# A change to a kernel

A Trainium2 kernel in raw Bass. Each change is traced through the code before it is run; then its result is given, and at the end why.

## The inputs

From the reference program:

~~~python
D_MODEL = 2048
BATCH = 1
SEQ = 256
DEPTH = 2
N_A_LAYERS = max(DEPTH // 2, 1)
N_B_LAYERS = DEPTH - N_A_LAYERS
SSM_EXPAND = 2
D_INNER = SSM_EXPAND * D_MODEL
SSM_HEAD_DIM = 64
SSM_HEADS = D_INNER // SSM_HEAD_DIM
SSM_GROUPS = 8
D_STATE = 128
D_CONV = 4
CHUNK = 128
GN = SSM_GROUPS * D_STATE
CONV_DIM = D_INNER + 2 * GN
D_IN_PROJ = D_INNER + CONV_DIM + SSM_HEADS
ATT_HEAD_DIM = 64
ATT_HEADS = D_MODEL // ATT_HEAD_DIM
KV_HEADS = 4
Q_PER_KV = ATT_HEADS // KV_HEADS
Q_WIDTH = ATT_HEADS * ATT_HEAD_DIM
KV_WIDTH = KV_HEADS * ATT_HEAD_DIM
WINDOW = 128
ROT_DIM = ATT_HEAD_DIM // 4
ROPE_THETA = 500000.0
ALPHA = (2.0 * DEPTH) ** 0.25
BETA = (8.0 * DEPTH) ** -0.25
EPS = 1e-5
DEPTH_2 = 1
N_MIXERS = 2
GRID_W = 64
NA_HEADS = 16
NA_HEAD_DIM = D_MODEL // NA_HEADS
WIN_H = 8
WIN_W = 16
ML_PROJ_FACTOR = 2
ML_INNER = ML_PROJ_FACTOR * D_MODEL
ML_HEADS = 4
ML_HEAD_DIM = ML_INNER // ML_HEADS
ML_QKV_BLOCK = 4
ML_CONV_K = 4
ML_CHUNK = 64
MLP_HIDDEN = 4 * D_MODEL
def setup_inputs(seed=0):
    out = dict(first_inputs(seed))
    for name, value in second_inputs(seed + 1).items():
        if name != "x":
            out[name + "_2"] = value
    return out
def setup_inputs(seed=0):
    import zlib
    import numpy as np
    out = dict(_drawn_inputs(seed))
    spreads = {}
    factors = {'a_conv_b': 5.252,
     'a_norm_w': 7.383,
     'kv_b': 8.0,
     'b_q_bias': 8.0,
     'b_sinks': 8.0,
     'norm_mix_2': 7.775,
     'norm_mlp_2': 9.415,
     'na_q_gain_2': 8.0,
     'na_k_gain_2': 8.0,
     'na_rel_bias_2': 2.903}
    for name, (base, spread) in spreads.items():
        noise = np.random.default_rng([zlib.crc32(name.encode()), seed]).standard_normal(out[name].shape)
        drawn = base * np.exp(spread * noise) if base else spread * noise
        out[name] = __import__('jax').numpy.asarray(drawn.astype(out[name].dtype))
    for name, factor in factors.items():
        out[name] = (out[name] * factor).astype(out[name].dtype)
    return out
~~~

## The kernel

This version passes the check below. Parts that the changes do not touch are left out, as marked.

~~~python
import numpy as np
import concourse.bass as bass
from concourse import mybir
from concourse.alu_op_type import AluOpType as ALU
from contextlib import ExitStack
F32 = mybir.dt.float32
F32R = mybir.dt.float32r
I32 = mybir.dt.int32
ACT = mybir.ActivationFunctionType
AX = mybir.AxisListType
P = 128
T = 256
D = 2048
GROUPS = 8
ALPHA = 4.0 ** 0.25
EPS = 1e-5
RMS_EPS = 1e-6
NEG = -1e30
SPAN = 40
KEYS = 4 * SPAN
MAGIC = 12582912.0
CST = {"ident": (0, 128), "causal": (128, 384), "swa": (512, 384), "invf": (896, 8)}
CST_N = 904
PAR = {"conv_w": (0, 192), "conv_b": (192, 48), "d": (240, 32), "norm_w": (272, 32), "mix": (304, 16),
       "mlp": (320, 16), "qg": (336, 1), "kg": (337, 1), "dtb": (338, 1), "alog": (339, 1), "g0": (340, 16), "b0": (356, 16),
       "g1": (372, 16), "b1": (388, 16)}
PAR_N = 404
# ... lines 28 to 31 left out
    before = np.where(i[None, :] <= i[:, None], 0.0, NEG)
# ... lines 33 to 42 left out
    def __init__(self, queue, emit, after):
        self.queue, self.emit, self.after = queue, emit, after
        self.needed, self.count, self.hi = False, 0, None
    def point(self):
        return self.queue.sem, self.count
class Landed:
    def __init__(self, sem, count):
        self.sem, self.count = sem, count
    def point(self):
        return self.sem, self.count
def flat(after):
    for x in after:
        if isinstance(x, (list, tuple)):
            yield from flat(x)
        elif x is not None:
            yield x
class Queue:
    def __init__(self, sem):
        self.sem, self.steps = sem, []
    def __call__(self, emit, *after):
        after = list(flat(after))
        for x in after:
            if isinstance(x, Step):
                x.needed = True
        self.steps.append(Step(self, emit, after))
        return self.steps[-1]
    def dma(self, slot, emit, *after):
        slot["count"] += 16
        self(lambda e: emit(e).then_inc(slot["sem"], 16), *after)
        return Landed(slot["sem"], slot["count"])
    def number(self):
        n = 0
        for s in self.steps:
            n += s.needed
            s.count = n
    def issue(self, eng):
        seen = {}
        for s in self.steps:
            for sem, count in (x.point() for x in s.after):
                if seen.get(sem.name, 0) < count:
                    eng.wait_ge(sem, count)
                    seen[sem.name] = count
            i = s.emit(eng)
            if s.needed:
                i.then_inc(self.sem, 1)
class Shelf:
    def __init__(self, items):
        self.free = [(i, ()) for i in items]
    def take(self):
        while not self.free:
            yield
        return self.free.pop(0)
    def give(self, item, *after):
        self.free.append((item, after))
class Turns:
    def __init__(self):
        self.now, self.idle, self.work = 0, 0, []
    def start(self, gen, wait=0):
        self.work.append([self.now + wait, gen])
    def turn(self):
        self.now += 1
        for item in list(self.work):
            if item[0] <= self.now:
                try:
                    item[0] = self.now + (next(item[1]) or 1)
                except StopIteration:
                    self.work.remove(item)
    def ended(self):
        while self.work:
            yield
    def until(self, gen):
        for n in range(10000):
            try:
                next(gen)
            except StopIteration as e:
                return e.value
            self.turn()
        raise RuntimeError("work that waits for itself")
def build(nc, a):
    ctx = ExitStack()
    with ctx:
        def sem(name):
            return ctx.enter_context(nc.semaphore(name))
        def slot(name):
            return {"sem": sem("s_" + name), "count": 0}
        base = -(-nc.sbuf_base // 32) * 32
        size = 212800
        ctx.enter_context(nc.sbuf_tensor("arena", [P, size // 4], F32))
        class Region:
            def __init__(self, at, n):
                self.at, self.end = at, at + n
            def __call__(self, name, shape, dt=F32):
                n = -(-4 * int(np.prod(shape[1:])) // 32) * 32
                t = nc.alloc_sbuf_tensor_at(name, shape, dt, offset=base + self.at, align_bytes=32)
                self.at += n
                assert self.at <= self.end, (name, self.at, self.end)
                return t
        ps = ctx.enter_context(nc.psum_tensor("ps", [P, 8, 512], F32))
        NH, NL = 5, 8
# ... lines 142 to 146 left out
        XT, YT = ring.end, ring.end + 32768
        KEEP = YT + 65536
        RES = KEEP + 6400
        REST = RES + 16384
        RESTN = size - REST
        area = Region(XT, 32768)
# ... lines 153 to 159 left out
        def C(name):
            o, n = CST[name]
            return cst[:, o:o + n]
        def R(name, i=0, rows=P):
            o = PAR[name][0] + i
            return par[0:rows, o:o + 1]
        ident = C("ident")
        PE, S, V, G, SP = (Queue(sem(n)) for n in ("s_pe", "s_act", "s_dve", "s_pool", "s_sp"))
        turns = Turns()
        pairs = Shelf([(0, 1), (2, 3)])
        banks = Shelf([4, 5, 6, 7])
        def act(func, out, x, *after, **kw):
            return S(lambda e: e.activation(out, x, func, **kw), *after)
        def copy(out, x, *after, **kw):
            return act(ACT.Copy, out, x, *after, **kw)
        def tt(op, out, x, y, *after):
            return V(lambda e: e.tensor_tensor(out, x, y, op), *after)
        def ts(out, x, s, op, *after):
            return V(lambda e: e.tensor_scalar(out, x, s, None, op), *after)
        def ts2(out, x, s, op, s2, op2, *after):
            return V(lambda e: e.tensor_scalar(out, x, s, s2, op, op2), *after)
        def stt(out, x, s, op, y, op2, *after):
            return V(lambda e: e.scalar_tensor_tensor(out, x, s, y, op, op2), *after)
        def low(out, x, hi, made_hi, *after):
            q = tt(ALU.subtract, out, x, hi.bitcast(F32), made_hi, *after)
            q.hi = made_hi
            return q
        def mul(out, x, y, *after, start=True, stop=True):
            return PE(lambda e: e.matmul(out, x, y, start=start, stop=stop, skip_group_check=True), *after)
        def flip(out, x, *after):
            eye = ident if x.shape[0] == P else cst[0:x.shape[0], 0:x.shape[0]]
            return PE(lambda e: e.transpose(out, x, eye), *after, l_cst)
        def rsqrt(out, x, t1, t2, *after, rests=0):
            q = ts(t1.bitcast(I32), x.bitcast(I32), 1, ALU.logical_shift_right, *after)
            h = ts(t2, x, -0.5, ALU.mult)
            q = ts2(out.bitcast(I32), t1.bitcast(I32), -1, ALU.mult, 0x5f3759df, ALU.add, q)
            for n in range(3):
                if n < rests:
                    yield
                q = tt(ALU.mult, t1, out, out, q)
                q = tt(ALU.mult, t1, t1, t2, q, h)
                q = stt(out, t1, 1.5, ALU.add, out, ALU.mult, q)
            return q
        s_raw = [slot(f"raw{i}") for i in range(NL)] + [slot("second")]
        slots, landed, high, split, used = [], {}, {}, {}, {}
        def unit(src, first, nk, kind, act, done, apart=None):
            u = {"nk": nk, "kind": kind, "act": act, "done": done, "apart": apart, "left": [3 * nk, 3 * nk]}
            return [(u, j, src, first + j) for j in range(nk // 2)]
        def held_back(units, n):
            a, b = units[:2]
            for part in (a[:-n], b[:-n], a[-n:], b[-n:], *units[2:]):
                slots.extend(part)
        def cuts(i):
            return [slice(0, 512), slice(512, 1024)] if i == 0 else [slice(0, 1024)]
        def fetch(i, part=0):
            _, _, src, n = slots[i]
            c = cuts(i)[part]
            landed[i, part] = SP.dma(s_raw[i % NL if part == 0 else NL], lambda e: e.dma_start(raw[:, i % NL, c], a[src][n, :, c]), used.get(i - NL))
        def top(i, part=0):
            c = cuts(i)[part]
            high[i] = high.get(i, []) + [copy(whi[:, i % NH, c], raw[:, i % NL, c], landed[i, part], used.get(i - NH))]
        def rest_of(i, part=0):
            c = cuts(i)[part]
            split[i] = split.get(i, []) + [low(wlo[:, i % NL, c], raw[:, i % NL, c], whi[:, i % NH, c], high[i][part])]
        def maker(u, k, part, t=None):
            while True:
                q = u["act"](k)[2]
                if isinstance(q, list):
                    q = [x[part] for x in (q if t is None else q[t:t + 1])]
                    if None not in q:
                        return q
                elif q is not None:
                    return q if part else q.hi
                yield
        def place_of(i, k, z, n):
            return z[:, i % n, (k % 2) * 512:(k % 2) * 512 + 512]
        def open_banks(u):
            if "banks" not in u:
                u["banks"], u["free"] = turns.until(pairs.take())
# ... lines 239 to 279 left out
                def some(t, parts, *of):
                    return [(i + m, 2 * (j + m) + h, t, p) for m in of for h in range(2) for p in parts]
# ... lines 282 to 306 left out
        def fetch_x(first, n):
            k = slice(first, first + n)
            l = SP.dma(s_x[first], lambda e: e.dma_start(xraw[:, k, :], a["xt"][:, k, :]))
            h = copy(xhi[:, k, :], xraw[:, k, :], l)
            x0_made[k] = [low(xlo[:, k, :], xraw[:, k, :], xhi[:, k, :], h)] * n
        def x0_act(k):
            return xhi[:, k, :], xlo[:, k, :], x0_made[k]
# ... lines 314 to 337 left out
        scratch = nc.dram_tensor("scratch", [64, T], F32).ap()
        dt_tok = small[:, 0:128].rearrange("p (t h) -> p t h", t=2)
        q_ones = G(lambda e: e.memset(ones[:, :], 1.0))
        had = {}
        def by_tok(ap):
            return ap.rearrange("p (t h) -> p t h", t=2)
        def time_steps():
# ... lines 345 to 351 left out
            for k in range(16):
                mul(ps[:, b, 0:T], wdhl[:, k, :, :].rearrange("p s h -> p (s h)"), xhi[:, k, :], qw, x0_made[k], free, start=k == 0, stop=False)
                q = mul(o, wdhl[:, k, 0, :], xlo[:, k, :], start=False, stop=k == 15)
            x, e1, mx, d, s, s2, p, dt, ct = (z[:, :] for z in d64)
            q = ts(x, o, R("dtb", rows=64), ALU.add, q, l_par)
# ... lines 357 to 377 left out
            for t in range(2):
                flip(ps[:, b, t * 64:t * 64 + 64], dt[:, t * P:t * P + P], q_dt, free)
            q = flip(ps[:, b, P:P + 64], acol[:, :], q_ac)
            qd = V(lambda e, o=by_tok(ps[:, b, 0:P]): e.tensor_copy(dt_tok, o), q)
            qr = V(lambda e, o=ps[:, b, P:P + 64]: e.tensor_copy(arow[:, :], o), q)
# ... lines 383 to 388 left out
            for t in range(2):
                mul(ps[0:64, b, t * P:t * P + P], da_tok[:, t, :], tri, q, free)
                mul(ps[:, b, T + t * 64:T + t * 64 + 64], tri, da_tok[:, t, :])
            q = mul(ps[:, b, T + 128:T + 192], ones[:, :], da_tok[:, 0, :], q_ones)
            qc = V(lambda e, o=ps[0:64, b, 0:T]: e.tensor_copy(ct, o), q)
            had["cum_out"] = G.dma(slot("cum_out"), lambda e: e.dma_start(scratch, ct), qc)
# ... lines 395 to 398 left out
        ORDER = [(g, n) for g in range(GROUPS) for n in ("B", "C", "x0", "x1", "x2", "x3", "z0", "z1", "z2", "z3")]
        ths = Shelf(range(4))
        made, freed = {}, {}
        def place(g, n):
            if n[0] == "z":
                return zs[:, int(n[1]), :]
            if n[0] == "x":
                return xs[g % 2][:, int(n[1]), :]
            return bc[g % 2][:, "BC".index(n), :]
        def taps(g, n):
            blk = 4 * g + int(n[1]) if n[0] == "x" else 32 + 8 * "BC".index(n) + g
            return [cwb[:, blk * 4 + k:blk * 4 + k + 1] for k in range(4)], cwb[:, 192 + blk:193 + blk]
        def in_done(blocks):
            def run(u):
# ... lines 413 to 416 left out
                ev, seen, tanh = {}, [], {}
                for b, (g, n) in enumerate(blocks):
                    if b in conv:
                        w, bias = taps(g, n)
                        ev[b] = act(ACT.Identity, pl[b], o[b], u["end", b // 2], freed.get((g - 2, n)), q_cwb, bias=bias, scale=w[3])
                    else:
                        ev[b] = copy(pl[b], o[b], u["end", b // 2], freed.get((g - 1, n)), scale=0.5)
                bank_left = {b: ev[b | 1] for b in conv}
                yield
# ... lines 426 to 430 left out
                for b in range(4):
# ... lines 432 to 435 left out
                    else:
                        tanh[b] = i, act(ACT.Tanh, th[:, i, :], o[b], free, u["end", b // 2], scale=0.5)
                        seen.append(tanh[b][1])
                pairs.give(u["banks"], seen)
                yield
                for b, x in enumerate(blocks):
                    i, q = tanh[b]
                    if b == 2:
# ... lines 444 to 448 left out
            return run
        area = Region(YT, 65536)
        yhi = area("yhi", [P, 32, T], F32R)
        ylo = area("ylo", [P, 32, T], F32R)
        y_made = [None] * 32
        s_cum = slot("cum_in")
        args, decays, mms = Shelf(range(2)), Shelf(range(2)), Shelf(range(4))
        def y_act(k):
            return yhi[:, k, :], ylo[:, k, :], y_made[k]
        def state_space(g):
            Bm, Cm, X = bc[g % 2][:, 0, :], bc[g % 2][:, 1, :], xs[g % 2]
# ... lines 460 to 464 left out
            b, free = yield from banks.take()
            mul(ps[:, b, 0:T], Bm[:, 0:P], Cm, made[g, "B"], made[g, "C"], free)
            q = mul(ps[:, b, T:384], Bm[:, P:T], Cm[:, P:T])
            freed[g, "B"] = freed[g, "C"] = q
            yield
# ... lines 470 to 472 left out
            for t in range(2):
                b, free = yield from banks.take()
                for j in range(4):
                    q = flip(ps[:, b, j * P:j * P + P], X[:, j, t * P:t * P + P], made[g, f"x{j}"], free)
                yield
                q_xc.append(tt(ALU.mult, xc[:, t, :].rearrange("p (h d) -> p h d", h=8), ps[:, b, :].rearrange("p (h d) -> p h d", h=8),
# ... lines 479 to 495 left out
            for step in range(8 + 4):
# ... lines 497 to 505 left out
                if step % 2 == 0 and step >= 4:
# ... lines 507 to 510 left out
                    for i in range(2):
                        im, q = ready_mm[2 * j + i]
                        h = (2 * j + i) * 64
                        mul(ps[64 * i:64 * i + 64, b, c:c + T], xc[:, 0, h:h + 64], mm[:, im, 0:T], q, q_xc, yfree[j // 2], stop=False)
                    for i in range(2):
                        im, q = ready_mm[2 * j + i]
                        h = (2 * j + i) * 64
                        q_y = mul(ps[64 * i:64 * i + 64, b, c + P:c + T], xc[:, 1, h:h + 64], mm[:, im, T:384], start=False)
                        mms.give(im, q_y)
                yield
# ... lines 521 to 548 left out
            for t in range(2):
                q = mul(ps[:, b, T + t:T + t + 1], ssum[:, t * P:t * P + P], ones[:, 0:1], sums[3], free, q_ones)
            freed["ssum"] = q
            yield
# ... lines 553 to 556 left out
            for t in range(2):
                q_r = mul(ps[:, b, t * P:t * P + P], rr[:, t:t + 1].to_broadcast([P, P]), ident, q)
            freed["rr"] = q_r
            yield
            for j in range(4):
                ys[j] = stt(y2[:, j, :], y2[:, j, :], R("norm_w", 4 * g + j), ALU.mult, ps[:, b, 0:T], ALU.mult, q_r, ys[j])
                if j == 1:
                    yield
            banks.give(b, ys[3])
            yield
            his = [copy(yhi[:, 4 * g + j, :], y2[:, j, :], ys[j]) for j in range(4)]
            yield
            for j in range(4):
                y_made[4 * g + j] = low(ylo[:, 4 * g + j, :], y2[:, j, :], yhi[:, 4 * g + j, :], his[j])
                if j == 1:
                    yield
            freed["y2"] = y_made[4 * g + 3]
        for n in range(20):
            slots += unit("w_in", 8 * n, 16, "feat", x0_act, in_done(ORDER[4 * n:4 * n + 4]))
        area = Region(REST, RESTN)
        lngb = area("lngb", [P, 2, D])
        att = Region(REST, 16384)
        vt = area("vt", [P, 2, 256])
        kt = area("kt", [P, 4, 2, T])
        kvb = area("kvb", [P, 544])
        kpad = area("kpad", [P, 2, 4, 192])
        rope_s = area("rope_s", [P, 4, 2, 64])
        gate = Region(area.at - 2048 - 6144, 8192)("gate", [P, 2, 2, 512])
        stats = small[:, 0:48].rearrange("p (t c s) -> p t c s", t=2, c=4)
        s_gb = slot("gb")
        def load_gb(layer, *after):
            for n, name in enumerate(("ln_g", "ln_b")):
                l = G.dma(s_gb, lambda e, n=n, name=name: e.dma_start(lngb[:, n, :], a[name][layer, :].partition_broadcast(P)), *after)
            return l
        def residual(n, t, u, *after):
            c = slice(512 * n, 512 * n + 512)
            q = stt(res[:, t, c], res[:, t, c], ALPHA, ALU.mult, ps[:, u["banks"][t], :], ALU.add, u["end", t], *after)
            return q, V(lambda e: e.bn_stats(stats[:, t, n, :], res[:, t, c]), q)
        def add_done(n, before=None):
            def run(u):
                yield
                while before and before not in had:
                    yield
                pairs.give(u["banks"], [residual(n, t, u, had.get(before))[0] for t in range(2)])
            return run
        def flips(c, half, q):
            b, free = yield from banks.take()
            ks = [4 * c + 2 * half + i for i in range(2)]
            for i, k in enumerate(ks):
                for t in range(2):
                    f = flip(ps[:, b, i * T + t * P:i * T + t * P + P], res[:, t, k * P:k * P + P], q, free)
            return b, ks, f
        def into_x(c, gain, to, q):
            for half in range(2):
                b, ks, f = yield from flips(c, half, q)
                for i, k in enumerate(ks):
                    h = act(ACT.Identity, xhi[:, k, :], ps[:, b, i * T:i * T + T], f, scale=R(gain, k))
                for i, k in enumerate(ks):
                    to[k] = l = stt(xlo[:, k, :], ps[:, b, i * T:i * T + T], R(gain, k), ALU.mult, xhi[:, k, :].bitcast(F32), ALU.subtract, h)
                    l.hi = h
                banks.give(b, l)
        lnt = Region(REST + 18432, 8192)("lnt", [P, 4, 512])
        lnts = Shelf(range(4))
        def layer_norm(scale, shift, to, gb, squares=None, then=None):
            mv = small[:, 48:52].rearrange("p (t s) -> p t s", t=2)
            rs, t1, t2, var = ([small[:, 52 + 2 * i + t:53 + 2 * i + t] for t in range(2)] for i in range(4))
            scaled, added, ahead, halves = {}, {}, [], []
            def centre(c, t):
                r = slice(512 * c, 512 * c + 512)
                return ts2(res[:, t, r], res[:, t, r], mv[:, t, 0:1], ALU.subtract, rs[t], ALU.mult, scaled[t])
            def turned(ks, tiles, q):
                b, free = yield from banks.take()
                n = P * len(tiles)
                for j, k in enumerate(ks):
                    for t in tiles:
                        at = j * n + (t - tiles[0]) * P
                        f = flip(ps[:, b, at:at + P], res[:, t, k * P:k * P + P], q, free)
                i, free = yield from lnts.take()
                for j, k in enumerate(ks):
                    g = act(ACT.Identity, lnt[:, i, j * n:j * n + n], ps[:, b, j * n:j * n + n], f, free, had[gb, "cols"],
                            scale=scale(k), bias=shift(k))
                banks.give(b, g)
                x = lnt[:, i, 0:n * len(ks)].rearrange("p (k t) -> p k t", k=len(ks))
                o = slice(ks[0], ks[-1] + 1), slice(tiles[0] * P, tiles[-1] * P + P)
                h = copy(xhi[:, o[0], o[1]], x, g)
                for k in ks:
                    for t in tiles:
                        to[k][t][0] = h
                def lows():
                    l = low(xlo[:, o[0], o[1]], x, xhi[:, o[0], o[1]], h)
                    for k in ks:
                        for t in tiles:
                            to[k][t][1] = l
                    lnts.give(i, l)
                    return l
                return lows
            def run(u, t):
# ... lines 654 to 694 left out
                pend = None
                for c in range(5):
                    yield
                    if c < 4:
                        r = slice(512 * c, 512 * c + 512)
                        qb = [tt(ALU.mult, res[:, t, r], res[:, t, r], lngb[:, 0, r], l, had[gb]) for t in range(2)]
                        qb = [tt(ALU.add, res[:, t, r], res[:, t, r], lngb[:, 1, r], qb[t]) for t in range(2)]
                        had[gb, "end"] = qb
                    if squares and pend:
                        squares(c - 1, pend)
                    pend = qb
                if then:
                    turns.start(then())
            return run
        def prepare_ln1():
            while y_made[31] is None:
                yield
            had["x"] = G.dma(slot("xres"), lambda e: e.dma_start(res[:, :, :], a["x"]), y_made[31])
            had["gb0"] = load_gb(0, y_made[31])
            had["gb0", "cols"] = l_par
            had["kvb"] = G.dma(slot("kvb"), lambda e: e.dma_start(kvb[:, :], a["kvb"][0, :].partition_broadcast(P)), y_made[31])
            had["pad"] = G(lambda e: e.memset(kpad[:, :, :, :], 0.0), y_made[31])
        x1_made = [[[None, None] for t in range(2)] for k in range(16)]
        def x1_act(k):
            return xhi[:, k, :], xlo[:, k, :], x1_made[k]
        norm1 = layer_norm(lambda k: R("g0", k), lambda k: R("b0", k), x1_made, "gb0")
        held_back([unit("w_ao", 16 * n, 32, "tok", y_act, add_done(n, "x")) for n in range(3)] + [unit("w_ao", 48, 32, "tok", y_act, norm1, "end")], 2)
        pos = small[:, 192:194].bitcast(I32)
        cos, sin = (small[:, 160 + 16 * i:176 + 16 * i].rearrange("p (t f) -> p t f", t=2) for i in range(2))
        def rope_tables():
            l = G.dma(slot("pos"), lambda e: e.dma_start(pos, a["pos"]))
            pf = small[:, 194:196]
            q = V(lambda e: e.tensor_copy(pf, pos), l)
            ang, k, kh, kl, r, h2, sn, cn = (rope_t[:, i, :] for i in range(8))
            flat16 = lambda z: z.rearrange("p t f -> p (t f)")
            q = tt(ALU.mult, by_tok(ang), pf.unsqueeze(2).to_broadcast([P, 2, 8]),
                   C("invf").unsqueeze(1).to_broadcast([P, 2, 8]), q, l_cst)
            yield
            q = ts2(k, ang, float(np.float32(0.5 / np.pi)), ALU.mult, MAGIC, ALU.add, q)
            q = ts(k, k, MAGIC, ALU.subtract, q)
            q = ts2(kh, k, 1.0 / 4096, ALU.mult, MAGIC, ALU.add, q)
            q = ts2(kh, kh, MAGIC, ALU.subtract, 4096.0, ALU.mult, q)
            q = tt(ALU.subtract, kl, k, kh, q)
# ... lines 738 to 764 left out
            qb = ts2(flat16(cos), sn, -2.0, ALU.mult, 1.0, ALU.add, qb)
            had["rope"] = [qa, qb]
        def rope(x, heads, *after):
            a1, a2 = x[:, :, :, 0:8], x[:, :, :, 8:16]
            cb_, sb_ = (z.unsqueeze(2).to_broadcast([P, 2, heads, 8]) for z in (cos, sin))
            m = [rope_s[:, i, :, 0:8 * heads].rearrange("p t (h f) -> p t h f", h=heads) for i in range(4)]
            after = (after, had["rope"])
            q1 = tt(ALU.mult, m[0], a1, cb_, after)
            q2 = tt(ALU.mult, m[1], a2, sb_)
            q3 = tt(ALU.mult, m[2], a2, cb_)
            q4 = tt(ALU.mult, m[3], a1, sb_)
            q1 = tt(ALU.subtract, a1, m[0], m[1], q1, q2, q4)
            q2 = tt(ALU.add, a2, m[2], m[3], q3, q4)
            return [q1, q2]
        kt_made = {}
        def kv_done(u):
            yield
            heads = lambda z: z.rearrange("p (h d) -> p h d", h=4)
            qs = []
            for t in range(2):
                b = u["banks"][t]
                qs.append(tt(ALU.add, kpad[:, t, :, 64:128], heads(ps[:, b, 0:256]), heads(kvb[:, 0:256]), u["end", t], had["kvb"], had["pad"]))
                qs.append(tt(ALU.add, vt[:, t, :], ps[:, b, 256:512], kvb[:, 256:512]))
            pairs.give(u["banks"], qs)
            had["v"] = qs[3]
            yield
            q = had["roped"] = rope(kpad[:, :, :, 64:128], 4, qs)
            yield 4
            for h in range(4):
                b, free = yield from banks.take()
                for e in range(2):
                    for t in range(2):
                        f = flip(ps[:, b, e * T + t * P:e * T + t * P + P], kpad[:, t, h, 64 - 64 * e:192 - 64 * e], q, free)
                yield
                kt_made[h] = copy(kt[:, h, :, :], ps[:, b, :].rearrange("p (e t) -> p e t", e=2), f)
                banks.give(b, kt_made[h])
        slots += unit("w_kv", 0, 16, "tok", x1_act, kv_done, "start")
        area = Region(YT, 65536)
        ghi = area("ghi", [P, 16, T], F32R)
        glo = area("glo", [P, 16, T], F32R)
        ot = area("ot", [P, 16, T])
        qt = area("qt", [P, 2, 512])
        qT = area("qT", [P, 4, T])
        qb = area("qb", [P, 2, 512])
        sms = att("sms", [P, 8, 384])
        red = att("red", [P, 2, 5, 4, 2])
        pts = [att(f"pt{i}", [P, 384]) for i in range(2)] + [area(f"pt{i}", [P, 384]) for i in range(2, 4)]
        qts, qTs, sm_free, pt_free, red_free = Shelf([0]), Shelf([0]), Shelf(range(8)), Shelf(pts), Shelf(range(2))
        s_qb = [slot("qb0"), slot("qb1")]
        l_qb = {}
        ot_made = [None] * 16
        def prepare_q():
            while "v" not in had:
                yield
            for g in range(4):
                while g > 1 and ("q", g - 2) not in had:
                    yield
                l_qb[g] = G.dma(s_qb[g % 2], lambda e, g=g: e.dma_start(
                    qb[:, g % 2, :], a["qb"][0, 512 * g:512 * g + 512].partition_broadcast(P)), had["v"], had.get(("q", g - 2)))
        def q_done(g):
            def run(u):
                yield
                _, free = yield from qts.take()
                while g not in l_qb:
                    yield
                qs = [tt(ALU.add, qt[:, t, :], ps[:, u["banks"][t], :], qb[:, g % 2, :], u["end", t], l_qb[g], free) for t in range(2)]
                had["q", g] = qs
                pairs.give(u["banks"], qs)
                yield
                q = had["roped"] = rope(qt[:, :, :].rearrange("p t (h d) -> p t h d", h=8), 8, qs)
                yield 2
                _, free2 = yield from qTs.take()
                fs = []
                for half in range(2):
                    b, free = yield from banks.take()
                    for j in range(2):
                        for t in range(2):
                            f = flip(ps[:, b, j * T + t * P:j * T + t * P + P], qt[:, t, (2 * half + j) * P:(2 * half + j) * P + P], q, free)
                    fs.append((b, f))
                qts.give(0, f)
                yield
                made = []
                for half, (b, f) in enumerate(fs):
                    made.append(copy(qT[:, 2 * half:2 * half + 2, :], ps[:, b, :].rearrange("p (j t) -> p j t", j=2), f, free2, scale=0.125))
                    banks.give(b, made[half])
                for quad in range(2):
                    turns.start(quad_attention(g, quad, made), 1 + 4 * quad)
            return run
        def quad_attention(g, quad, qT_made):
            ir, rfree = yield from red_free.take()
            mx, nm, es, ss, rd = (red[:, ir, i, :, :] for i in range(5))
            sinks = kvb[:, 512 + 8 * g + 4 * quad:516 + 8 * g + 4 * quad].unsqueeze(2).to_broadcast([P, 4, 2])
            spans = ((0, slice(0, P)), (1, slice(P, 384)))
            idx, tops = [], []
            for pr in range(2):
                scored = []
                for i in range(2 * pr, 2 * pr + 2):
                    h = 4 * quad + i
                    b, free = yield from banks.take()
                    mul(ps[:, b, 0:P], qT[:, h // 2, 0:P], kt[:, g, h % 2, 0:P], qT_made, kt_made[g], free)
                    f = mul(ps[:, b, P:384], qT[:, h // 2, P:T], kt[:, g, h % 2, :])
                    scored.append((b, f))
                if quad == 1 and pr == 1:
                    qTs.give(0, f)
                yield
                for i, (b, f) in enumerate(scored):
                    im, free = yield from sm_free.take()
                    q = tt(ALU.add, sms[:, im, :], ps[:, b, 0:384], C("swa"), f, free, had["gb0", "end"])
                    banks.give(b, q)
                    for t, r in spans:
                        tops.append(V(lambda e, o=mx[:, 2 * pr + i, t:t + 1], x=sms[:, im, r]: e.tensor_reduce(o, x, AX.X, ALU.max), q, rfree))
                    idx.append(im)
            q = tt(ALU.max, nm, mx, sinks, tops)
            q = ts(nm, nm, -1.0, ALU.mult, q)
            q2 = tt(ALU.add, es, sinks, nm, q)
            yield
            q2 = act(ACT.Exp, es, es, q2)
            pn, fs, held, ex = [], [], [], {}
            def exps(pr):
                ex[pr] = [act(ACT.Exp, sms[:, idx[i], r], sms[:, idx[i], r], q, bias=nm[:, i, t:t + 1], accum_out=ss[:, i, t:t + 1])
                          for i in (2 * pr, 2 * pr + 1) for t, r in spans]
            def divided(pr):
                c = slice(2 * pr, 2 * pr + 2)
                w = tt(ALU.add, rd[:, c, :], ss[:, c, :], es[:, c, :], ex[pr], q2)
                w = V(lambda e: e.reciprocal(rd[:, c, :], rd[:, c, :]), w)
                for i in (2 * pr, 2 * pr + 1):
                    pn.append([ts(sms[:, idx[i], r], sms[:, idx[i], r], rd[:, i, t:t + 1], ALU.mult, w) for t, r in spans])
            def turned(pr):
                for i in (2 * pr, 2 * pr + 1):
                    b, free = yield from banks.take()
                    for j in range(3):
                        f = flip(ps[:, b, j * P:j * P + P], sms[:, idx[i], j * P:j * P + P], pn[i], free)
                    sm_free.give(idx[i], f)
                    fs.append((b, f))
            def copied(pr):
                for b, f in fs[2 * pr:2 * pr + 2]:
                    pt, free = yield from pt_free.take()
                    held.append((pt, copy(pt[:, :], ps[:, b, 0:384], f, free)))
                    banks.give(b, held[-1][1])
            def valued(pr):
                for n in (2 * pr, 2 * pr + 1):
                    pt, c = held[n]
                    o = ps[64 * (n % 2):64 * (n % 2) + 64, ob, pr * T:pr * T + T]
                    mul(o, vt[:, 0, g * 64:g * 64 + 64], pt[:, 0:T], c, had["v"], ofree, stop=False)
                    f = mul(o[:, P:T], vt[:, 1, g * 64:g * 64 + 64], pt[:, T:384], start=False)
                    pt_free.give(pt, f)
                return f
# ... lines 912 to 928 left out
            yield
            k = 4 * g + 2 * quad
            ot_made[k] = ot_made[k + 1] = copy(ot[:, k:k + 2, :], ps[:, ob, :].rearrange("p (k t) -> p k t", k=2), f)
            banks.give(ob, ot_made[k])
        for n in range(4):
# ... lines 934 to 936 left out
        def g_act(k):
            return ghi[:, k, :], glo[:, k, :], g_made[k]
        def gate_done(n):
            def run(u):
                yield
                got = []
                for j in range(2):
                    i, free = yield from gates.take()
                    o = ps[:, u["banks"][j], :]
                    copy(gate[:, i, 0, :], o, u["end", j], free, had["roped"], scale=0.5)
                    got.append((i, act(ACT.Tanh, gate[:, i, 1, :], o, scale=0.5)))
                pairs.give(u["banks"], [q for _, q in got])
                yield
                for j, (i, q) in enumerate(got):
                    k = 4 * n + 2 * j
                    while ot_made[k] is None:
                        yield
                    gz = gate[:, i, 0, :]
                    q = stt(gz, gate[:, i, 1, :], 1.0, ALU.add, gz, ALU.mult, q)
                    got[j] = i, tt(ALU.mult, gz, gz, ot[:, k:k + 2, :].rearrange("p k t -> p (k t)"), q, ot_made[k])
                    yield
                his = []
                for j, (i, q) in enumerate(got):
                    k = 4 * n + 2 * j
                    his.append(copy(ghi[:, k:k + 2, :], gate[:, i, 0, :].rearrange("p (k t) -> p k t", k=2), q))
                for j, (i, q) in enumerate(got):
                    yield
                    k = 4 * n + 2 * j
                    g_made[k] = g_made[k + 1] = low(glo[:, k:k + 2, :], gate[:, i, 0, :].rearrange("p (k t) -> p k t", k=2), ghi[:, k:k + 2, :], his[j])
                    gates.give(i, g_made[k])
            return run
# ... lines 968 to 970 left out
        def prepare_ln2():
            while ot_made[15] is None or ot_made[14] is None:
                yield
            had["gb1"] = load_gb(1, ot_made)
            mix = par[:, 304:320]
            q = tt(ALU.mult, gm, par[:, 372:388], mix, l_par)
            had["gb1", "cols"] = [q, tt(ALU.mult, bm, par[:, 388:404], mix)]
        area = Region(REST, RESTN)
        bias = area("bias", [P, 2, 4, 2 * KEYS])
        sm2 = area("sm2", [P, 5 * 512 + 48])
# ... lines 981 to 987 left out
        def squares(c, qs):
            for t in range(2):
                had["sq"] = act(ACT.Square, junk[:, :], res[:, t, 512 * c:512 * c + 512], qs, had.get("sq"), accum_out=sqs[:, t, c:c + 1])
        def row_scale(out, rests):
            q = V(lambda e: e.tensor_reduce(rms, sqs, AX.X, ALU.add), had["sq"], had.get("r_used"))
            q = ts2(rms, rms, 1.0 / D, ALU.mult, RMS_EPS, ALU.add, q)
            return (yield from rsqrt(out, rms, rt1, rt2, q, rests=rests))
        def scale_of_x2():
            yield
            q = yield from row_scale(r1, 0)
            had["r1"] = stt(r1m, r1, 1.0 / P, ALU.mult, r1, ALU.mult, q)
            had["gqk"] = stt(gqk, R("qg"), 128.0 ** -0.5, ALU.mult, R("kg"), ALU.mult, l_par)
        def scale_of_x3():
            yield
            q = yield from row_scale(r2, 2)
            had["r2"] = tt(ALU.mult, r2, r2, r2, q)
        x2_made = [[[None, None] for t in range(2)] for k in range(16)]
        def x2_act(k):
            return xhi[:, k, :], xlo[:, k, :], x2_made[k]
        norm2 = layer_norm(lambda k: gm[:, k:k + 1], lambda k: bm[:, k:k + 1], x2_made, "gb1", squares, scale_of_x2)
        held_back([unit("w_bo", 8 * n, 16, "tok", g_act, add_done(n)) for n in range(3)] + [unit("w_bo", 24, 16, "tok", g_act, norm2, "end")], 2)
        area = Region(YT, 65536)
        ohi = area("ohi", [P, 16, T], F32R)
        olo = area("olo", [P, 16, T], F32R)
# ... lines 1012 to 1020 left out
        def o_act(k):
            return ohi[:, k, :], olo[:, k, :], o_made[k]
        def v_done(n):
            def run(u):
                yield
                while "r1" not in had:
                    yield
                qs = [act(ACT.Identity, v2[:, t, 512 * n:512 * n + 512], ps[:, u["banks"][t], :], u["end", t], had["r1"], scale=r1[:, t:t + 1])
                      for t in range(2)]
                pairs.give(u["banks"], qs)
                v2_made[n] = qs
                if n == 0:
                    turns.start(load_bias())
            return run
        s_bias = [slot("bias0"), slot("bias1")]
        def in_reach(i):
            z = sm2[:, 512 * i:512 * i + 560].rearrange("p (t z) -> p t z", t=2)[:, :, 0:256]
            return z.rearrange("p t (r c) -> p t r c", r=4)[:, :, :, 0:SPAN]
        def grid(z):
            return z.rearrange("p (r c) -> p r c", r=4)
        def load_bias():
            had["zeros"] = G(lambda e: e.memset(sm2[:, :], 0.0), v2_made[0])
            for n in range(4):
                i, free = yield from bias_free.take()
                l_bias[n] = i, G.dma(s_bias[i], lambda e, n=n, i=i: e.dma_start(
                    bias[:, i, :, :].rearrange("p h k -> p (h k)"), a["bias"][n, :, :]), free, v2_made[0])
        def head_norm(u, dst, free):
            yield
            qs = []
            for t in range(2):
                for h in range(4):
                    q = had["sq"] = act(ACT.Square, junk[:, 0:P], ps[:, u["banks"][t], h * P:h * P + P], u["end", t], had["sq"],
                                        accum_out=hs[:, 4 * t + h:4 * t + h + 1])
            yield
# ... lines 1055 to 1068 left out
        def to_heads(dst, src, q, free2, scale):
            qs, fs = [], []
            for half in range(2):
                b, free = yield from banks.take()
                for j in range(2):
                    for t in range(2):
                        f = flip(ps[:, b, j * T + t * P:j * T + t * P + P], src[:, t, (2 * half + j) * P:(2 * half + j) * P + P], q, free)
                fs.append((b, f))
            yield
            for half, (b, f) in enumerate(fs):
                o = ps[:, b, :].rearrange("p (j t) -> p j t", j=2)
                if scale is None:
                    out = dst[:, :, 2 * half:2 * half + 2, :].rearrange("p t j (r c) -> p t (j r) c", r=4)
                    qs.append(copy(out, ps[:, b, :].rearrange("p (j r t c) -> p t (j r) c", j=2, r=4, t=2), f, free2))
                else:
                    qs.append(act(ACT.Identity, dst[:, 2 * half:2 * half + 2, :], o, f, free2, had["gqk"], scale=scale))
# ... lines 1085 to 1087 left out
        def k_done(n):
            def run(u):
                i, free = yield from kqs.take()
                q = yield from head_norm(u, kq[:, i, :, :], free)
                _, free = yield from kT2s.take()
                kT2_made[n], f = yield from to_heads(kT2, kq[:, i, :, :], q, free, gqk)
                kqs.give(i, f)
            return run
# ... lines 1096 to 1173 left out
        def o_parts(k, b, f):
            both = ps[:, b, :].rearrange("p (t k c) -> p t k c", t=2, c=32)
            hi, lo = (z[:, k:k + 2, :].rearrange("p k (r t c) -> p t (k r) c", r=4, t=2) for z in (ohi, olo))
            q = copy(hi, both, f)
            yield
            o_made[k] = o_made[k + 1] = low(lo, both, hi, q)
            banks.give(b, o_made[k])
# ... lines 1181 to 1187 left out
        def x3_act(k):
            return xhi[:, k, :], xlo[:, k, :], x3_made[k]
        def o_done(n):
            def run(u):
                c = slice(512 * n, 512 * n + 512)
                if n < 3:
                    yield
                qs = [tt(ALU.add, res[:, t, c], res[:, t, c], ps[:, u["banks"][t], :], u["end", t]) for t in range(2)]
                pairs.give(u["banks"], qs)
                if n < 3:
                    yield 2
                yield from into_x(n, "mlp", x3_made, qs)
                squares(n, qs)
                if n == 3:
                    turns.start(scale_of_x3())
            return run
        held_back([unit("w_o", 8 * n, 16, "tok", o_act, o_done(n)) for n in range(4)], 2)
        area = Region(YT, 65536)
        hhi = area("hhi", [P, 32, T], F32R)
        hlo = area("hlo", [P, 32, T], F32R)
        area = Region(REST, RESTN)
# ... lines 1209 to 1212 left out
        def h_act(half):
            return lambda k: (hhi[:, k, :], hlo[:, k, :], h_made[half][k])
# ... lines 1215 to 1261 left out
        on = {"fetched": 0, "topped": 0, "split": 0}
# ... lines 1263 to 1303 left out
        def _(eng):
            SP.issue(eng)
        @block.scalar
        def _(eng):
            S.issue(eng)
        @block.vector
        def _(eng):
            V.issue(eng)
        @block.gpsimd
        def _(eng):
            G.issue(eng)
        @block.tensor
        def _(eng):
            PE.issue(eng)
def tiles(w, cols=512):
    k, n = w.shape
    t = w.reshape(k // 256, 2, P, n // cols, cols).transpose(3, 0, 2, 1, 4)
    return np.ascontiguousarray(t).reshape(-1, P, 2 * cols)
def features(v):
    v = np.asarray(v)
    t = v.reshape(v.shape[:-1] + (-1, P))
    return np.moveaxis(t, (-1, -2), (0, 1))
# ... lines 1326 to 1341 left out
    def put(name, v, rows=P):
        o, n = PAR[name]
        p[0:rows, o:o + n] = np.asarray(v).reshape(rows, n)
# ... lines 1345 to 1377 left out
def neighbours(rel):
    col = np.arange(64)
    start = np.clip(col - 8, 0, 48)
    half, row, c, key_row, key_c = np.meshgrid(np.arange(2), np.arange(4), np.arange(32), np.arange(4), np.arange(SPAN), indexing="ij")
    c, key_c = c + 32 * half, key_c + 24 * half
    reach = (key_c >= start[c]) & (key_c < start[c] + 16)
    out = np.full((16,) + reach.shape, NEG, np.float32)
    out[:, reach] = rel[:, (key_row - row + 7)[reach], (key_c - c + 15)[reach]]
    return np.ascontiguousarray(out.reshape(4, 4, 2, P, KEYS).transpose(0, 3, 1, 2, 4)).reshape(4, P, 8 * KEYS)
def kernel(**inputs):
    import concourse.bacc as bacc
    from concourse.bass_utils import run_bass_kernel_spmd
    nc = bacc.Bacc("TRN2", target_bir_lowering=False, num_devices=1)
    arrays, aps = {}, {}
    for name, v in lay_out(**inputs).items():
        arrays[f"in_{name}"] = v
        aps[name] = nc.dram_tensor(f"in_{name}", v.shape, mybir.dt.from_np(v.dtype), kind="ExternalInput").ap()
    aps["out"] = nc.dram_tensor("out", (1, T, D), F32, kind="ExternalOutput").ap()
    build(nc, aps)
    return run_bass_kernel_spmd(nc, [arrays], core_ids=[0]).results[0]["out"]
~~~

## The check

Each version is built for the chip and then run in the instruction-level simulator with its race detector on. The run must end, and the outputs must be finite and agree with the reference within bounds. A version can fail by a data race, a semaphore race, a deadlock, NaN or inf, wrong values, a read of memory that it has not written, or a refusal by the build. The simulator fills memory that was never written with NaN and refuses most reads of bytes that still belong to an earlier tile.

## Change 1, to the kernel above

~~~diff
--- before.py
+++ after.py
@@ -577,9 +577,9 @@
         lngb = area("lngb", [P, 2, D])
         att = Region(REST, 16384)
         vt = area("vt", [P, 2, 256])
-        kt = area("kt", [P, 4, 2, T])
+        kt = area("kt", [P, 4, T])
         kvb = area("kvb", [P, 544])
-        kpad = area("kpad", [P, 2, 4, 192])
+        krows = area("krows", [P, 2, 4, 128])
         rope_s = area("rope_s", [P, 4, 2, 64])
         gate = Region(area.at - 2048 - 6144, 8192)("gate", [P, 2, 2, 512])
         stats = small[:, 0:48].rearrange("p (t c s) -> p t c s", t=2, c=4)
@@ -713,7 +713,6 @@
             had["gb0"] = load_gb(0, y_made[31])
             had["gb0", "cols"] = l_par
             had["kvb"] = G.dma(slot("kvb"), lambda e: e.dma_start(kvb[:, :], a["kvb"][0, :].partition_broadcast(P)), y_made[31])
-            had["pad"] = G(lambda e: e.memset(kpad[:, :, :, :], 0.0), y_made[31])
         x1_made = [[[None, None] for t in range(2)] for k in range(16)]
         def x1_act(k):
             return xhi[:, k, :], xlo[:, k, :], x1_made[k]
@@ -783,20 +782,21 @@
             qs = []
             for t in range(2):
                 b = u["banks"][t]
-                qs.append(tt(ALU.add, kpad[:, t, :, 64:128], heads(ps[:, b, 0:256]), heads(kvb[:, 0:256]), u["end", t], had["kvb"], had["pad"]))
+                qs.append(tt(ALU.add, krows[:, t, :, 0:64], heads(ps[:, b, 0:256]), heads(kvb[:, 0:256]), u["end", t], had["kvb"]))
                 qs.append(tt(ALU.add, vt[:, t, :], ps[:, b, 256:512], kvb[:, 256:512]))
             pairs.give(u["banks"], qs)
             had["v"] = qs[3]
             yield
-            q = had["roped"] = rope(kpad[:, :, :, 64:128], 4, qs)
+            q = had["roped"] = rope(krows[:, :, :, 0:64], 4, qs)
+            q = V(lambda e: e.tensor_copy(krows[:, :, :, 64:128], krows[:, :, :, 0:64]), q)
             yield 4
-            for h in range(4):
+            for h in (0, 2):
                 b, free = yield from banks.take()
-                for e in range(2):
+                for i in range(2):
                     for t in range(2):
-                        f = flip(ps[:, b, e * T + t * P:e * T + t * P + P], kpad[:, t, h, 64 - 64 * e:192 - 64 * e], q, free)
-                yield
-                kt_made[h] = copy(kt[:, h, :, :], ps[:, b, :].rearrange("p (e t) -> p e t", e=2), f)
+                        f = flip(ps[:, b, i * T + t * P:i * T + t * P + P], krows[:, t, h + i, :], q, free)
+                yield
+                kt_made[h] = kt_made[h + 1] = copy(kt[:, h:h + 2, :], ps[:, b, :].rearrange("p (h t) -> p h t", h=2), f)
                 banks.give(b, kt_made[h])
         slots += unit("w_kv", 0, 16, "tok", x1_act, kv_done, "start")
         area = Region(YT, 65536)
@@ -857,13 +857,15 @@
             spans = ((0, slice(0, P)), (1, slice(P, 384)))
             idx, tops = [], []
             for pr in range(2):
-                scored = []
-                for i in range(2 * pr, 2 * pr + 2):
-                    h = 4 * quad + i
-                    b, free = yield from banks.take()
-                    mul(ps[:, b, 0:P], qT[:, h // 2, 0:P], kt[:, g, h % 2, 0:P], qT_made, kt_made[g], free)
-                    f = mul(ps[:, b, P:384], qT[:, h // 2, P:T], kt[:, g, h % 2, :])
-                    scored.append((b, f))
+                two = []
+                for i in range(2):
+                    two.append((yield from banks.take()))
+                h, scored = 2 * quad + pr, [None, None]
+                for t, n in ((0, P), (1, T)):
+                    for i, (b, free) in enumerate(two):
+                        r = slice(64 * i, 64 * i + 64)
+                        f = mul(ps[:, b, t * P:t * P + n], qT[r, h, t * P:t * P + P], kt[r, g, 0:n], qT_made, kt_made[g], free)
+                        scored[i] = b, f
                 if quad == 1 and pr == 1:
                     qTs.give(0, f)
                 yield
~~~

### Trace

**Step 1. The diff, hunk by hunk.**
- Hunk 1: `kt` goes from [P,4,2,256] to [P,4,256]; `kpad` [P,2,4,192] becomes `krows` [P,2,4,128]. Every later buffer of `area` moves, and so does `gate`, placed from `area.at`.
- Hunk 2: the Pool memset of `kpad` and `had["pad"]` go.
- Hunk 3: `kv_done` adds bias into `krows[...,0:64]`, ropes it, copies it to `[64:128]` on the Vector queue, and flips two heads per bank instead of one.
- Hunk 4: `quad_attention` takes two banks, then issues scores with K=64 on partitions 0:64 and 64:128 of `qT` and `kt`.

**Step 2. Byte map.** Offsets are from REST, and each size is already a multiple of 32.
- `lngb` takes 2·2048·4 = 16384: 0..16384. `att` shares it.
- `vt` takes 2048: 16384..18432.
- Before: `kt` 8192, 18432..26624; `kvb` 544·4 = 2176, 26624..28800; `kpad` 6144, 28800..34944; `rope_s` 2048, 34944..36992.
- After: `kt` 4096, 18432..22528; `kvb` 22528..24704; `krows` 4096, 24704..28800; `rope_s` 28800..30848.

The sum shrinks, so space is no concern. Two buffers are placed by hand: `gate` and `lnt`.

**Step 3. Does the `had["pad"]` removal lose a wait?** The adds in `kv_done` still wait on `u["end", t]` and `had["kvb"]`. The memset provided zeros for the padded halves, and no printed line names `kpad` any more. `krows[...,64:128]` is written by `V(lambda e: e.tensor_copy(...), q)`, where `q` is the list of both rope results, and the flips wait on that copy. Every element flipped is written first. Four-byte SBUF operands are legal on Vector. Closed.

**Step 4. Are the flips and `kt` right?** For h=0: i=0 fills columns 0..255 of the bank from `krows[:, t, 0, :]`, and i=1 fills 256..511 from head 1. The `p (h t)` copy puts head 0 in `kt[:,0,:]` and head 1 in `kt[:,1,:]`. For h=2 it fills heads 2 and 3. Each input is [128,128], and its transpose has dimension d on row d and again on row 64+d. `kt_made[0..3]` are all set. Closed.

**Step 5. Do the half-array scores compute the same heads?** For quad 0, pr 0: h=0, i=0 uses rows 0:64, which is head 0, and i=1 uses rows 64:128, head 1. For quad 1, pr 1: h=3, so heads 6 and 7. The old code used `h // 2` with h = 4·quad+2·pr+i, giving the same index. The old odd/even padding zeroed the other head; the slice now excludes it. For t=0, output columns 0:128 use `kt[r,g,0:128]`; for t=1, columns 128:384 use all 256 keys. The softmax spans (0:128, 128:384) agree. Both operands start on the same partition, 0 or 64.

**Step 6. Can the two row tiles collide in PSUM?** The Trainium skill's PSUM page warns that different row tiles must not write one bank × quadrant at once. `two` holds two different banks, and i picks between them, so the two tiles write different banks. Within one bank, both t writes use the same row tile. The second `start=True` clears has_written bits only; the first group is finished and its data stays. `f` ends as the last matmul for i=1; the last for i=0 has its own step in `scored[0]`. `qTs.give(0, f)` carries the later one on the same PE queue, where the skill states matmuls complete in program order. Closed.

**Step 7. Could two quads each hold a bank and wait for ever?** The old loop also took one bank, kept it, and took the second before the evacuation. The held maximum per quad at this point is unchanged at two. The score issue simply moves after both takes. Whether `ob` is held then is in left-out lines, but this hunk does not change that take. No new cycle shows.

**Step 8. Where does `gate` land now?** It starts at 30848−2048−6144 = 22656 and ends at 30848. `kvb` is 22528..24704, so `gate[:,0,0,:]` (22656..24704) covers `kvb` elements 32..543, the sinks at 512..543 included. Formerly the start was 28800, exactly the end of `kvb`. `copy(gate[:, i, 0, :], o, u["end", j], free, had["roped"], scale=0.5)` names no sink reader, while `quad_attention` reads `sinks` in `tt(ALU.max, nm, mx, sinks, tops)`. An earlier `act(ACT.Exp, es, es, q2)` on the same Scalar queue, if emitted before the gate copy, would supply the wait. Which comes first depends on turns that left-out lines set. This is a possible fault only.

**Step 9. Where does `lnt` lie?** `lnt = Region(REST + 18432, 8192)("lnt", [P, 4, 512])` is absolute: 18432..26624. That was exactly the old `kt`, which is written only after norm 1. Now slot 0 is 18432..20480, slot 1 20480..22528, slot 2 22528..24576 and slot 3 24576..26624. Slots 0 and 1 cover `kt`. Slot 2 covers `kvb` elements 0..511; slot 3 covers elements 512..543, then `krows`. Is `kvb` live during norm 1?

**Step 10. Follow `kvb`.** `prepare_ln1` issues `had["kvb"] = G.dma(slot("kvb"), ... kvb[:, :] ..., y_made[31])`. It waits only for the last `y` part, so it precedes the attention output projection and norm 1. `norm1` then runs `turned`, whose `act(ACT.Identity, lnt[:, i, ...], ps[...], f, free, had[gb, "cols"], ...)` waits on a flip, the slot's last low and `l_par`. None is the `kvb` semaphore. The printed waiter for `had["kvb"]` is `kv_done`, a later unit fed by norm 1's own output.

The x and gain loads come earlier on Pool, but waiting for their semaphores does not complete the bias DMA, which is issued after them.

**Step 11. Is slot 2 really used?** `lnts = Shelf(range(4))` pops from the front and appends on give. Takes go 0, 1, 2, 3, then return. One take uses one bank of 512 columns, and 16 feature tiles × 256 tokens fill eight such takes, so slots 2 and 3 are each taken. The calls themselves sit in left-out lines of `run`, but all of `xhi` must be built through this helper.

**Step 12. Effect.** The DMA writes `kvb` and the Scalar engine writes `lnt` slot 2 over the same bytes, with no semaphore between them. If the DMA lands first, as is likely, the bias and the sinks are replaced by normalised activations, and `kv_done` adds those to K and V. The values would be wrong as well. The unordered write pair is met first, during norm 1, before any output is compared.

**Step 13. Weighing.** The score and transpose rewrite holds. Two hand-placed buffers break with the smaller layout. The `lnt` overlap on the pending `kvb` load does not depend on turn counts, and comes first; `gate` over the sinks is second. The race detector is expected to report the DMA write of `kvb` against the Scalar write of `lnt`. Were the detector to miss it, wrong values would follow on a chip.

Verdict before the run: it fails with a data race (chance of passing: 3 in 100).

### Result

The version failed with a data race.

~~~text
RaceCondition: Single-core race (core 0)
WRITE(lnt_100) without proper synchronization with prior op WRITE(kvb_96) that updates s_kvb to 16, but this WRITE only waited on s_kvb >= 0. The prior op is SDMA packets on SWDGE queue 0 (qPoolDynamic) engines 0,1,2,3,4,5,6,7,8,9,10,11,12,13,14,15 (#13 on engine 0).
Prior Instruction I-9382 :  PL DMACopy out=[dt.float32@kvb_96_set:[[544, 128], [1, 544]]] in=[dt.float32@in_kvb_set:[[0, 128], [1, 544]]] queue=qPoolDynamic mode=Copy oob_is_err=True cce_op=AluOpType.bypass single_packet=False ant_dge_precooked=False  update:S[s_kvb]+=16
Current Instruction I-3000 : ACT Activation wait:S[s_pe]>=354 out=[dt.float32@lnt_100_set+1024:[[2048, 128], [1, 128]]] in=[dt.float32@ps_set+2048:[[4096, 128], [1, 128]], dt.float32@par_55_set+360:[[404, 128], [1, 1]], dt.float32@par_55_set+344:[[404, 128], [1, 1]], 0] func=ActivationFunctionType.Identity 
~~~

## Trying a fix

Steps 9 and 10 found this fault: `lnt_100_set+1024` is slot 2 at byte 22528, where `kvb_96` now starts, and the activation waits on `s_pe` but not on `s_kvb`. Returning `kvb` to 26624 cures it; `gate` needs the same care, by step 8.

~~~diff
--- before.py
+++ after.py
@@ -579,8 +579,8 @@
         vt = area("vt", [P, 2, 256])
         kt = area("kt", [P, 4, T])
+        krows = area("krows", [P, 2, 4, 128])
         kvb = area("kvb", [P, 544])
-        krows = area("krows", [P, 2, 4, 128])
         rope_s = area("rope_s", [P, 4, 2, 64])
-        gate = Region(area.at - 2048 - 6144, 8192)("gate", [P, 2, 2, 512])
+        gate = Region(area.at - 2048, 8192)("gate", [P, 2, 2, 512])
         stats = small[:, 0:48].rearrange("p (t c s) -> p t c s", t=2, c=4)
         s_gb = slot("gb")
~~~

`kt` and `krows` now fill 18432..26624, exactly `lnt`, and both are written after norm 1. `kvb` is back at 26624..28800. `gate` keeps its former bytes, 28800..36992, clear of the sinks; it covers `rope_s`, whose use the `had["roped"]` wait orders. The remaining risks are the unrun half-array scores and gate timing set by left-out lines. Both look sound, so a pass is likely. Chance of passing: 88 in 100.

The patched version passed the check.

The pass confirms, in the simulator, the new byte layout together with the half-array scores; no hunk was tested alone, and it was not run on a chip. The patch cures the fault: `kvb` shares no byte with `lnt` or `gate`, and no wait is added. `gate` now begins over `rope_s` instead of ending over it. Its order against later ropes rests on left-out lines. `lnt` keeps its fixed offset, which could be tied to `kt`.

## Why change 1 failed

The deciding rule is on the Trainium skill's DMA page: only the full semaphore count shows that a DMA's data has landed, and the Scalar write of `lnt` had waited for nothing that shows this of the `kvb` load. Before the change no wait was needed, since `lnt` lay exactly over the 8192-byte `kt`, written only after norm 1, and `kvb` began behind it.

A chip would be harmed too: a load landing early has its bias overwritten by normalised data before `kv_done` reads it, and one landing during norm 1 can spoil `lnt`. Of this race, only a load landing after those slots' last use in norm 1 would do no harm, since `kv_done` waits for the load before it reads. Not run on a chip.

The trace in hindsight. The trace's verdict was right, and steps 9 and 10 decided it.

Step 10 is wrong on a side point: `w_ao` takes its input from `y_act`, the state-space output, so it is not the attention output projection. The wait for `y_made[31]` also does not put the load before that projection, because products on earlier `y` parts need not wait for it. What matters, that nothing orders the load against the `lnt` writes, holds. Step 11 rests partly on left-out lines of `run`. Its "fill eight such takes" holds only if every take fills 512 columns. The reported write is 128 columns wide, so that take used one token tile, and the take count is not printed. The message settles that slot 2 is used.

The possible fault of step 8, `gate` at 22656..30848 over the sinks, was not reported. The patched version does not have it, since `gate` starts at 28800, where `kvb` ends. Its pass supports, in the simulator, steps 3 to 7 on the flips, half-array scores and banks.

To carry over. When a change resizes or moves a buffer in a bump-allocated region, recompute in bytes what every hand-placed alias (`lnt`, `gate`) now overlaps, and check that its accesses are ordered against the loads, writes and reads of the buffers on those bytes.
